# A change to a kernel

A Trainium2 kernel in Tile. Each change is traced through the code before it is run; then its result is given, and at the end why.

## The inputs

From the reference program:

~~~python
D_MODEL = 1024
BATCH = 1
SEQ = 256
DEPTH = 2
D_BRANCH = 512
M_HEADS = 4
M_HEAD_DIM = D_BRANCH // M_HEADS
M_CHUNK = 64
M_CONV = 4
R_BLOCKS = 8
R_BLOCK_DIM = D_BRANCH // R_BLOCKS
R_CONV = 4
R_C = 8.0
A_HEADS = 8
A_HEAD_DIM = D_BRANCH // A_HEADS
IDX_HEADS = 8
IDX_DIM = 64
TOPK_MAX = 256
Q_BLOCK = 128
ROPE_THETA = 10000.0
D_FF = 3 * D_MODEL
FFN_CONV = 3
EPS = 1e-6
IN_SPLITS = (
    2 * D_BRANCH,
    D_BRANCH,
    D_BRANCH,
    M_HEADS,
    M_HEADS,
    D_BRANCH,
    D_BRANCH,
    D_BRANCH,
    D_BRANCH,
    D_BRANCH,
    IDX_HEADS * IDX_DIM,
    IDX_DIM,
    IDX_HEADS,
    3 * D_MODEL,
)
N_IN = sum(IN_SPLITS)
DEPTH_2 = 1
D_MIX = 2 * D_MODEL
D_SSD = D_MIX // 2
D_SC = D_MIX - D_SSD
SSD_HEADDIM = 64
SSD_HEADS = D_SSD // SSD_HEADDIM
SSD_GROUPS = 4
SSD_HPG = SSD_HEADS // SSD_GROUPS
SSD_STATE = 128
SSD_CONV = 4
D_XBC = D_SSD + 2 * SSD_GROUPS * SSD_STATE
CHUNK = 128
SC_GROUPS = 16
SC_CONV = 3
N_META = 16
META_PAD = CHUNK - N_META
def setup_inputs(seed=0):
    out = dict(first_inputs(seed))
    for name, value in second_inputs(seed + 1).items():
        if name != "x":
            out[name + "_2"] = value
    return out
def setup_inputs(seed=0):
    import zlib
    import numpy as np
    out = dict(_drawn_inputs(seed))
    spreads = {}
    factors = {'mlstm_i_bias': 64.0,
     'rglru_b_a': 7.557,
     'rglru_b_x': 3.866,
     'ssd_norm_2': 10.044,
     'sc_norm_2': 11.072,
     'router_group_b_2': 24.818,
     'router_expert_b_2': 39.574,
     'norm_final_2': 8.067,
     'mlstm_conv_b': 2.917,
     'mlstm_norm': 2.784,
     'ssd_conv_b_2': 3.128,
     'norm_ffn_2': 7.451}
    for name, (base, spread) in spreads.items():
        noise = np.random.default_rng([zlib.crc32(name.encode()), seed]).standard_normal(out[name].shape)
        drawn = base * np.exp(spread * noise) if base else spread * noise
        out[name] = __import__('jax').numpy.asarray(drawn.astype(out[name].dtype))
    for name, factor in factors.items():
        out[name] = (out[name] * factor).astype(out[name].dtype)
    return out
~~~

## The kernel

This version passes the check below. Parts that the changes do not touch are left out, as marked.

~~~python
from contextlib import ExitStack
import concourse.bass as bass
import concourse.tile as tile
from concourse import mybir
from concourse._compat import with_exitstack
F32 = mybir.dt.float32
F32R = mybir.dt.float32r
I32 = mybir.dt.int32
BF16 = mybir.dt.bfloat16
AF = mybir.ActivationFunctionType
ALU = mybir.AluOpType
AX = mybir.AxisListType
PSUM = bass.MemoryType.PSUM
T = 256
NM = 16
TT2 = T + NM
D = 1024
KD = 8
# ... lines 19 to 27 left out
def tile_two_blocks(ctx: ExitStack, tc: tile.TileContext, I, out, dbg=None):
    nc = tc.nc
    V, S, G, PE = nc.vector, nc.scalar, nc.gpsimd, nc.tensor
    dbg = dbg or {}
    cp = ctx.enter_context(tc.tile_pool(name="cp", bufs=1))
    pp = ctx.enter_context(tc.tile_pool(name="pp", bufs=4, space=PSUM))
    pb = ctx.enter_context(tc.tile_pool(name="pb", bufs=4, space=PSUM))
    sp = ctx.enter_context(tc.tile_pool(name="sp", bufs=2))
    rings = {"raw": [], "whi": [], "wlo": []}
# ... lines 37 to 50 stand in the diff
        return ring_tile("whi", 1024, F32R), ring_tile("wlo", 1024, F32R)
    def bank():
        return pp.tile([128, 512], F32, name="mm")
    def cbank():
        return pb.tile([128, 512], F32, name="big")
    def long_sum():
        return [cbank().rearrange("p (m t) -> p m t", m=2) for _ in range(4)]
    def dump(name, ap):
        if name in dbg:
# ... lines 60 to 72 stand in the diff
    ld = ld_stack.enter_context(tc.tile_pool(name="ld", bufs=2))
    with tc.tile_pool(name="ini", bufs=1) as ini:
        ji = ini.tile([128, 256], I32, name="ji")
        ident = cp.tile([128, 128], F32, name="ident")
        with tc.high_priority(offset=FIRST):
            G.iota(ji, pattern=[[1, 256]], base=0, channel_multiplier=-1)
            V.tensor_scalar(ident, ji[:, :128], 0.0, None, op0=ALU.is_equal)
        quarter = cp.tile([128, 128], F32, name="quarter")
        V.memset(quarter, 0.25 / D)
# ... lines 82 to 88 left out
        rs = cp.tile([128, TT2], F32, name="rs")
        V.memset(rs[:, 0:NM], 1.0)
        hot = cp.tile([64, 32], F32R, name="hot")
        for b in (0, 32):
            V.tensor_copy(hot[b:b + 32], ident[b:b + 32, b:b + 32])
# ... lines 94 to 96 left out
        V.tensor_scalar(ge, ji, 0.0, None, op0=ALU.is_ge)
# ... lines 98 to 100 left out
        for qt in range(2):
# ... lines 102 to 105 left out
            vis.append(vq)
# ... lines 107 to 111 left out
        PE.matmul(o, lhsT=wh, rhs=xh, start=start, stop=False, skip_group_check=skip)
        PE.matmul(o, lhsT=wh, rhs=xl, start=False, stop=False, skip_group_check=skip)
        PE.matmul(o, lhsT=wl, rhs=xh, start=False, stop=stop, skip_group_check=skip)
    def split(hi, lo, src):
        S.activation(hi, src, AF.Copy)
        V.tensor_tensor(lo, src, hi.bitcast(F32), op=ALU.subtract)
    def split_rows(hl_, src, n):
        S.activation(hl_[0:n], src, AF.Copy)
        V.tensor_tensor(hl_[32:32 + n], src, hl_[0:n].bitcast(F32), op=ALU.subtract)
    def wload(src, a, b):
        raw = raw_tile()
        v = raw[:, :a * b].rearrange("p (a b) -> p a b", a=a)
        with tc.high_priority(offset=AHEAD):
            nc.sync.dma_start(v, src)
        return v
    def wsplit(v, a, b):
        hi, lo = split_tiles()
        h = hi[:, :a * b].rearrange("p (a b) -> p a b", a=a)
        l = lo[:, :a * b].rearrange("p (a b) -> p a b", a=a)
        with tc.high_priority(offset=AHEAD):
            split(h, l, v)
        return h, l
    def cols(w, c0, n, r0=0, k=KD):
        return w[r0:r0 + 128 * k, c0:c0 + n].rearrange("(k p) c -> p k c", p=128)
    def normed(k, n0, n1):
        return hh[:, k, n0:n1], hl[:, k, n0:n1]
    def proj(w, c0, consume, n0=NM, n1=TT2, per_k=None, x=normed, bank=bank):
        raw = wload(cols(w, c0, 256), KD, 256)
        wide = n1 - n0 > T
        if wide:
            outs = [bank()[:, :n1 - n0] for _ in range(2)]
        else:
            ps = bank().rearrange("p (m t) -> p m t", m=2)[:, :, :n1 - n0]
            outs = [ps[:, 0], ps[:, 1]]
        ws = {}
        def step(m, k):
            if m not in ws:
                ws[m] = wsplit(raw[:, :, 128 * m:128 * m + 128], KD, 128)
# ... lines 150 to 168 left out
    def load_few(parts, n):
        raw = raw_tile()[:, :KD * n].rearrange("p (k c) -> p k c", k=KD)
        c = 0
        for w, c0, m in parts:
            nc.sync.dma_start(raw[:, :, c:c + m], cols(w, c0, m))
            c += m
        hi, lo = (t.rearrange("p (k r c) -> p k r c", k=KD, c=n) for t in split_tiles())
        split(hi, lo, raw[:, :, None, :].to_broadcast([128, KD, 128 // n, n]))
        return (hi.rearrange("p k r c -> p k (r c)"), lo.rearrange("p k r c -> p k (r c)"))
    def proj_few(parts, n, n0, n1, x=normed):
        wh, wl = load_few(parts, n)
        ps = bank()[:, :n1 - n0]
# ... lines 181 to 183 left out
    def proj_tok(w, c0, consume):
        ps = [bank(), bank()]
        for c in range(2):
            raw = wload(cols(w, c0, 512, 512 * c, 4), 4, 512)
# ... lines 188 to 198 left out
    def down_step(acc, w2, first, last, rh, rl, done=None):
        raw = wload(w2, 2, 1024)
        ws = [wsplit(raw[:, i:i + 1], 1, 1024) for i in range(2)]
        pairs = [(0, 1), (2, 3), (4, 5), (6, 7)] if last else [range(KD)]
        for p, pair in enumerate(pairs):
# ... lines 204 to 208 left out
            if last:
                if p:
                    done(p - 1)
                xs = X[:, 2 * p:2 * p + 2, NM:]
# ... lines 213 to 216 left out
    def flush(keep=0):
        while len(later) > keep:
            f, *a = later.pop(0)
            f(*a)
    def defer(*call):
        flush()
        later.append(call)
    def defer_more(*call):
        later.append(call)
# ... lines 226 to 236 left out
    def square_sum(ps, lo=NM, hi=TT2, g=None, fast=True):
        n = hi - lo
        sums = []
        def step(k):
            if k % 2 == 0:
                sums.append(sp.tile([128, 2, T], F32, name="sq", bufs=2)[:, :, :n])
            if g is not None:
                S.activation(sums[-1][:, k % 2], X[:, k, lo:hi], AF.Square, scale=g[:, k:k + 1])
            elif k % 2:
                S.activation(sums[-1], X[:, k - 1:k + 1, lo:hi], AF.Square)
            if k % 2 and k > 1:
                V.tensor_tensor(sums[0], sums[0], sums.pop(), op=ALU.add)
# ... lines 249 to 254 left out
    def inv_root_cols(o, v, add=EPS / 4):
        q, z = (sp.tile([128, 2], F32, name=nm)[:, :v.shape[1]] for nm in ("cq", "cz"))
        S.activation(q, v, AF.Sqrt, bias=eps_c[:, 0:1])
        V.reciprocal(o, q)
        V.scalar_tensor_tensor(z, v, add, o, op0=ALU.add, op1=ALU.mult)
        V.tensor_tensor(z, z, q, op=ALU.add)
# ... lines 261 to 266 left out
    def inv_root(o, v, add=EPS / 4, bias=0):
        n = v.shape[1]
        q = sp.tile([128, T], F32, name="rq", bufs=1)[:v.shape[0], :n]
        S.activation(q, v, AF.Ln, bias=eps_c[:v.shape[0], bias:bias + 1])
        S.activation(q, q, AF.Exp, scale=-0.5)
        V.scalar_tensor_tensor(o, v, add, q, op0=ALU.add, op1=ALU.mult)
        V.tensor_tensor(o, o, q, op=ALU.mult)
        V.tensor_scalar(o, o, -0.25, 0.75, op0=ALU.mult, op1=ALU.add)
        V.tensor_tensor(o, o, q, op=ALU.mult)
    def scale_split(g, lo=NM, hi=TT2, ks=range(KD)):
        for k in ks:
            hn = sp.tile([128, T], F32, name="hn", bufs=4)[:, :hi - lo]
            V.scalar_tensor_tensor(hn, X[:, k, lo:hi], g[:, k:k + 1], rs[:, lo:hi], op0=ALU.mult, op1=ALU.mult)
            split(hh[:, k, lo:hi], hl[:, k, lo:hi], hn)
    def scaling(g, k0, n=4):
        def step(k):
            if (k + 1) % (KD // n) == 0:
                scale_split(g, ks=[k0 + k // (KD // n)])
        return step
# ... lines 286 to 299 stand in the diff
                    h, l = self.of(k)
                    g = self.g[:, k:k + 1]
                    S.activation(h, X[:, k, NM:], AF.Copy, scale=g)
                    ins = V.scalar_tensor_tensor(l, X[:, k, NM:], g, h.bitcast(F32), op0=ALU.mult, op1=ALU.subtract)
            return ins
    def conv(o, ps, w, b, taps, n):
        if b is None:
            S.activation(o, ps, AF.Copy, scale=w(taps - 1))
# ... lines 308 to 314 left out
        V.tensor_scalar(s, e, 2.0, None, op0=ALU.add)
        V.reciprocal(s, s)
        V.tensor_tensor(s, s, e, op=ALU.mult)
        V.tensor_tensor(s2, s, s, op=ALU.mult)
# ... lines 319 to 322 left out
        V.scalar_tensor_tensor(o, o, 2.0, s, op0=ALU.mult, op1=ALU.mult)
# ... lines 324 to 326 left out
        V.tensor_tensor(e, e, x, op=ALU.min)
        S.activation(e, e, AF.Exp)
        log1p_small(o, e, (s, s2))
        V.scalar_tensor_tensor(o, x, 0.0, o, op0=ALU.max, op1=ALU.add)
    def load_rows(name, parts, engs):
        n = sum(r for r, _ in parts)
# ... lines 333 to 337 left out
        def to_columns():
            ps = bank()[:, :n]
            PE.transpose(ps, rows[:n], ident[:n, :n])
# ... lines 341 to 343 left out
            for r, _ in parts:
                res.append(pc[:, r0:r0 + r])
# ... lines 346 to 348 left out
    def load_params(name, parts):
        return load_rows(name, parts, (G,))()
# ... lines 351 to 354 left out
    with ld_stack:
        with tc.high_priority(offset=FIRST):
            to_columns = load_rows("pg0", [(8, vec(I["norm_mix"][0])), (1, I["inv_freq"])], (nc.sync, G))
        xtok = [ld.tile([128, D], F32, name="xtok") for _ in range(2)]
# ... lines 359 to 361 left out
        with tc.high_priority(offset=FIRST):
            pos_i = ld.tile([128, T], I32, name="pos_i")
# ... lines 364 to 367 left out
        with tc.high_priority(offset=FIRST):
# ... lines 369 to 390 left out
            for q in range(2):
                for tt in range(2):
                    ps = bank().rearrange("p (m t) -> p m t", m=4)
                    for m in range(4):
                        c = 512 * q + 128 * m
                        PE.transpose(ps[:, m], xtok[tt][:, c:c + 128], ident)
                    xs = X[:, 4 * q:4 * q + 4, NM + 128 * tt:NM + 128 * tt + 128]
                    copies.append(S.activation(xs, ps, AF.Copy) if tt else V.tensor_copy(xs, ps))
# ... lines 399 to 403 left out
        first = ExitStack()
        first.enter_context(tc.issue_after(split_last.ins))
        with first:
            meta = ld.tile([16, D], F32, name="meta")
            G.dma_start(meta, I["meta_tokens_2"])
            ps = bank()[:, :128]
            for k in range(KD):
                PE.transpose(ps[:, 16 * k:16 * k + 16], meta[:, 128 * k:128 * k + 128], ident[:16, :16])
            V.tensor_copy(X[:, :, 0:NM], ps.rearrange("p (k t) -> p k t", k=KD))
    P1 = {}
    def params1(l):
        Q = P1[l] = {}
# ... lines 416 to 422 left out
        for nm in ("mnm", "rba", "rbx"):
            V.tensor_scalar(Q[nm], Q[nm], 0.5, None, op0=ALU.mult)
        ifb = Q["ifb"] = cp.tile([128, 8], F32, name=f"ifb{l}")
        G.dma_start(ifb[:, 0:4], dram(I["mlstm_i_bias"][l], 0, [[0, 128], [1, 4]]))
        G.dma_start(ifb[:, 4:8], dram(I["mlstm_f_bias"][l], 0, [[0, 128], [1, 4]]))
        for t_, nm in (("wa", "rglru_w_a"), ("wx", "rglru_w_x")):
            w_ = Q[t_] = b1.tile([128, 4, 128], F32, name=t_)
            G.memset(w_, 0.0)
            for b in range(2):
                G.dma_start(w_[64 * b:64 * b + 64, :, 64 * b:64 * b + 64],
                            I[nm][l].rearrange("(m b) d e -> b d m e", b=2)[b])
# ... lines 434 to 438 left out
        for nm, f in (("sc_n", -4.0), ("sc_p", 4.0)):
            Q[nm] = b1.tile([128, 4], F32, name=nm)
            V.tensor_scalar(Q[nm], splus, f, None, op0=ALU.mult)
    def block1(l):
# ... lines 443 to 445 left out
        def rope_into(dst, ps, c, s):
            n = ps.shape[1]
            sw = b1.tile([128, 2, T], F32, name="f2", bufs=6)[:, :n]
            for b in range(4):
                a = 32 * (b ^ 1)
                S.activation(sw[32 * b:32 * b + 32], ps[a:a + 32], AF.Copy)
            t1 = b1.tile([128, 2, T], F32, name="f2", bufs=6)[:, :n]
# ... lines 453 to 458 stand in the diff
        warm_root()
        st = bank()[:, :T]
        held = []
        raw = raws["mix"].of
        def q_root():
            total()
            urgent(inv_root)(rs[:, NM:], st)
            V.tensor_tensor(cs_r[:, 0], cos, rs[:, NM:], op=ALU.mult)
            V.tensor_tensor(cs_r[:, 1], sin, rs[:, NM:], op=ALU.mult)
        def rope_raw(dst):
            return lambda ps: rope_into(dst, ps, cs_r[:, 0], cs_r[:, 1])
# ... lines 470 to 472 left out
        with ExitStack() as after_x:
            for ins in copies[-2:] if l == 0 else ():
                after_x.enter_context(tc.issue_after(ins.ins))
            step, total = square_sum(st)
            proj(W, 4616, held.append, per_k=step, x=raw)
        proj(W, 4872, q1_done, per_k=at_step(ROOT_AT, q_root), x=raw)
        ps = proj_few([(W, 5128, 64)], 64, NM, TT2, raw)
        rope_raw(kiT[:, None, :])(ps[:, None, :])
        ps = proj_few([(W, 5192, 8), (W, 2048, 8)], 16, NM, TT2, raw)
        msb = b1.tile([16, T], F32, name="f1", bufs=4)
        V.tensor_tensor(msb, ps[0:16], rs[0:16, NM:], op=ALU.mult)
        proj(W, 3080, rope_raw(aq[:, 0:2]), per_k=scaling(g_mix, 0, 2), x=raw)
        if l == 0:
            params1(0)
        Q = P1[l]
# ... lines 488 to 491 left out
        def index_chain():
            for qt in range(2):
                n = 128 * (qt + 1)
                acc = b1.tile([128, n], F32, name=f"acc{qt}")
                for hp in (0, 2):
                    for j in range(2):
                        hs = slice(64 * j, 64 * j + 64)
                        ps = cbank().rearrange("p (m t) -> p m t", m=2)[:, :, :n]
                        for i in range(2):
                            PE.matmul(ps[:, i], lhsT=qi[hs, hp + i, 128 * qt:128 * qt + 128], rhs=kiT[hs, :n],
# ... lines 502 to 504 left out
                        for i in range(2):
                            h = 2 * (hp + i) + j
                            V.scalar_tensor_tensor(acc, rl[:, i], w8[:, qt, h:h + 1], vis[qt] if h == 0 else acc,
                                                   op0=ALU.mult, op1=ALU.add)
                    if qt == 1 and hp == 0:
# ... lines 510 to 520 left out
                bias.append(bq)
                dump(f"bias{l}{qt}", bq)
                yield
        def attention_chain():
            for qt, h0, nh in ((0, 0, 8), (1, 0, 4), (1, 4, 4)):
# ... lines 526 to 530 left out
                for p in range(0, nh // 2, 2):
                    for j in range(2):
                        hs = slice(64 * j, 64 * j + 64)
                        ps = cbank().rearrange("p (m t) -> p m t", m=2)[:, :, :n]
                        for i in range(2):
                            hp = h0 // 2 + p + i
# ... lines 537 to 542 left out
                nm = b1.tile([128, 8], F32, name="nm", bufs=2)[:, :nh]
# ... lines 544 to 555 left out
                for q in range(2):
# ... lines 557 to 563 left out
                    po = cbank()[:, :64 * len(hs)]
# ... lines 565 to 725 left out
        ra = f4([128, 4, T])
        rt = f4([128, 4, T])
        gr = f4([128, 4, T])
        yBh, yBl = (fp.tile([128, 4, T], F32R, name=nm, bufs=2) for nm in ("yh", "yl"))
        yCh, yCl = (fp.tile([128, 4, T], F32R, name=nm, bufs=2) for nm in ("yh", "yl"))
# ... lines 731 to 744 left out
        def mqk_done(c, ps):
            for j in range(2):
# ... lines 747 to 751 left out
                dst = (mq if m < 4 else mk)[:, m % 4]
# ... lines 753 to 773 left out
        for n, i in enumerate((1, 2, 0)):
# ... lines 775 to 780 left out
                yAh, yAl = (fp.tile([128, 4, T], F32R, name=nm, bufs=2) for nm in ("yh", "yl"))
            yh, yl = ((yAh, yAl), (yBh, yBl), (yCh, yCl))[i]
            for mp in range(4):
# ... lines 784 to 787 left out
                raw = wload(cols(I["w_branch"][l, i], 256 * mp, 256, 0, 4), 4, 256)
# ... lines 789 to 815 left out
        held = []
# ... lines 817 to 829 left out
        def u_done(f, pr, ps):
# ... lines 831 to 838 left out
            (defer if f != 1 else defer_more)(down_step, acc, cols(I["ffn_down"][l], 0, D, 256 * f, 2), f == 0, f == 11, mh, ml, raws["mix"])
        raw = raws["ffn"].of
        proj(Wu, 0, held.append, per_k=step, x=raw)
        proj(Wu, 3072, held.append, per_k=at_step(ROOT_AT, u_root), x=raw)
        for f in range(1, 12):
# ... lines 844 to 849 left out
            if f == 1:
                proj(Wu, 256, g1_done, per_k=scaling(g_ffn, 0), x=raw)
# ... lines 852 to 855 left out
            if f == 1:
                proj(Wu, 3072 + 256, lambda ps: u_done(f, pr, with_root(ps)), per_k=scaling(g_ffn, 4), x=raw)
# ... lines 858 to 866 left out
    def late_params():
        j3 = b1.tile([128, 128], I32, name="f1", bufs=4)
        G.iota(j3, pattern=[[1, 128]], base=0, channel_multiplier=-1)
        V.tensor_scalar(before[:, 0], j3, 0.0, None, op0=ALU.is_gt)
        V.memset(before[:, 1], 1.0)
# ... lines 872 to 877 left out
        for i, nm in enumerate(("dt_bias_2", "A_log_2")):
            G.dma_start(prow2[:, i], dram(I[nm][0], 0, [[0, 128], [1, 16]]))
        for b in range(2):
            G.dma_start(Dcol[64 * b:64 * b + 64], dram(I["D_skip_2"][0], b, [[0, 64], [2, 8]]))
        G.dma_start(rbias[:, 0:4], dram(I["router_group_b_2"][0], 0, [[0, 128], [1, 4]]))
        G.dma_start(rbias[:, 4:20], dram(I["router_expert_b_2"][0], 0, [[0, 128], [1, 16]]))
        G.dma_start(wr[:, :, 0:4], cols(I["router_group_w_2"][0], 0, 4))
        G.dma_start(wr[:, :, 4:20], cols(I["router_expert_w_2"][0], 0, 16))
        V.tensor_tensor(wr, wr, P2["b"][1][:, :, None].to_broadcast([128, KD, 20]), op=ALU.mult)
        g_f1 = P2["b"][0]
        V.tensor_tensor(g_f1e, g_f1, g_f1, op=ALU.mult)
        V.tensor_scalar(g_f1e, g_f1e, EPS, None, op0=ALU.add)
# ... lines 890 to 894 left out
        V.tensor_scalar(g_f1e, g_f1e, 0.5, None, op0=ALU.mult)
        V.tensor_tensor(g12, P2["a"][0], P2["b"][0], op=ALU.mult)
        warm_root()
        ps = bank()[:, :NM]
        step, total = square_sum(ps, 0, NM, fast=False)
        for k in range(KD):
            step(k)
        total()
        inv_root(rs[:, :NM], ps)
        scale_split(P2["a"][0], 0, NM)
        V.memset(rs[:, :NM], 1.0)
    prow2 = cp.tile([128, 2, 16], F32, name="prow2")
    Dcol = cp.tile([128, 8], F32, name="Dcol")
    g12 = cp.tile([128, 8], F32, name="g12")
    g_f1e = cp.tile([128, 8], F32, name="g_f1e")
    rbias = cp.tile([128, 20], F32, name="rbias")
    wr = cp.tile([128, KD, 20], F32, name="wr")
    before = cp.tile([128, 2, 128], BF16, name="before")
    down4 = cp.tile([128, 4], F32, name="down4")
    with c1:
        b1 = c1.enter_context(tc.tile_pool(name="b1", bufs=1, reuse_waits="tile"))
# ... lines 916 to 924 stand in the diff
            return f().rearrange("p (a b c) -> p a b c", a=shape[1], b=shape[2]) if len(shape) == 4 else \
                f()[:, :shape[1] * shape[2]].rearrange("p (a b) -> p a b", a=shape[1])
        for l in range(2):
# ... lines 928 to 936 stand in the diff
    g_f1, g_ffn = P2["b"]
    def roots():
        total()
        urgent(inv_root)(rs[:, NM:], st, EPS * EPS / 4, 1)
        tc.keep_in_program_order(S.activation(na, prow2[:, 1], AF.Exp))
    def residual():
        with tc.issue_after(z_ins[-1].ins):
            inv_root(s1, s1)
        for k in range(KD):
            V.scalar_tensor_tensor(X[:, k, NM:], X[:, k, NM:], g_f1[:, k:k + 1], s1, op0=ALU.mult, op1=ALU.mult)
# ... lines 947 to 952 left out
    Y = b2.tile([128, 16, T], F32, name="Y")
    dtp = b2.tile([128, 3, 16], F32, name="dtp")
    Ar = b2.tile([16, TT2], F32, name="Ar")
    Ak = b2.tile([128, 3, 16], F32, name="Ak")
    xdt = b2.tile([128, 3, D], F32, name="xdt")
    CB = b2.tile([128, 4, 416], F32, name="CB")
    tl = ((0, 128), (128, 256), (256, 272))
    def dt_chain(dts):
        ps = cbank()
        dt = b2.tile([128, 3, 16], F32, name="dt")
        V.memset(dt, 0.0)
        for i, (a, b) in enumerate(tl):
            PE.transpose(ps[:b - a, 16 * i:16 * i + 16], dts[:, a:b], ident[:16, :16])
# ... lines 966 to 974 left out
        ps = cbank()[0:16, :TT2]
        for i, (a, b) in enumerate(tl):
            PE.transpose(ps[:, a:b], dA[:b - a, i], ident[:b - a, :b - a])
        V.tensor_tensor_scan(Ar, ps, zero[0:16].to_broadcast([16, TT2]), 0.0, op0=ALU.add, op1=ALU.add)
        split_rows(rows2, Ar[:, NM:], 16)
        yield
        ps = cbank()
        for i, (a, b) in enumerate(tl):
            PE.transpose(ps[:b - a, 16 * i:16 * i + 16], Ar[:, a:b], ident[:16, :16])
# ... lines 984 to 986 left out
    def cb_chain():
        yield
        for g in range(4):
            ps = cbank()
            PE.matmul(ps[:, 0:256], lhsT=B2[:, g, 0:128], rhs=C2_[:, g, 16:272], start=True, stop=True)
            PE.matmul(ps[:, 256:400], lhsT=B2[:, g, 128:256], rhs=C2_[:, g, 128:272], start=True, stop=True)
            PE.matmul(ps[0:16, 400:416], lhsT=B2[:, g, 256:272], rhs=C2_[:, g, 256:272], start=True, stop=True)
            S.activation(CB[:, g, 0:400], ps[:, 0:400], AF.Copy, scale=0.25)
            S.activation(CB[0:16, g, 400:416], ps[0:16, 400:416], AF.Copy, scale=0.25)
            if g % 2:
                yield
    def xdt_chain():
        for q in range(2):
# ... lines 1000 to 1006 stand in the diff
            yield
    def ssd_decay(m):
        es = []
        for h in (2 * m, 2 * m + 1):
            ab = cbank()[:, :T]
            PE.matmul(ab, lhsT=hot[:, h:h + 1].to_broadcast([64, 128]), rhs=rows2, start=True, stop=True)
            e = b2.tile([128, 416], F32, name="se", bufs=4)
# ... lines 1014 to 1023 left out
            es.append(e)
        return es
    def ssd_chain():
        es = ssd_decay(0)
        yield
        for m in range(8):
            nxt = ssd_decay(m + 1) if m < 7 else None
            po = cbank()[:, :T]
            for i, (a, b) in enumerate(tl):
                c0, q0 = (0, 256, 400)[i], (0, 112, 240)[i]
                for j in range(2):
# ... lines 1035 to 1041 stand in the diff
        y = b2.tile([128, TT2], F32, name="cy", bufs=3)
# ... lines 1043 to 1049 stand in the diff
    held = []
    def sc_units(c):
        x = normed if c else raws["mix"].of
        gcs = [b2.tile([128, 258], F32, name="gc", bufs=3) for _ in range(2)]
        def c_done(m, ps):
            if c == 0:
                held.append(ps)
            elif c == 1:
                V.tensor_tensor(gcs[m], ps, rs[:, 14:], op=ALU.mult)
            else:
                S.activation(gcs[m], ps, AF.Copy)
        proj(W, 4112 + 256 * c, c_done, 14, TT2, (step, scaling(g12, 4), None, None)[c],
             raws["mix"].of if c < 2 else normed, cbank if c == 1 else bank)
        yield
        def h_done(m, ps):
            if c == 0 and len(held) < 4:
                held.append(ps)
# ... lines 1067 to 1073 left out
            y = Y[:, 8 + mm_]
            S.activation(y, gc[:, 2:258], AF.Copy, scale=xcw[:, 16 + mm_:17 + mm_])
# ... lines 1076 to 1078 left out
        proj(W, 5136 + 256 * c, h_done, 14, TT2, at_step(ROOT_AT, roots) if c == 0 else None, x)
        yield
        def b_done(ps):
            o = Y[:, 8 + 2 * c:10 + 2 * c]
            if c == 0:
                for m in range(2):
                    h_done(m, held[2 + m])
                V.tensor_tensor(o, o, rs[:, None, NM:].to_broadcast([128, 2, T]), op=ALU.mult)
            V.tensor_tensor(o, o, ps, op=ALU.mult)
        if c == 0:
            proj(W, 3088, b_done, per_k=scaling(g12, 0), x=x, bank=cbank)
        else:
            proj(W, 3088 + 256 * c, b_done)
        yield
# ... lines 1093 to 1099 stand in the diff
    V.memset(zw[0:64, 1, 32:33], 1.0 / 64)
    V.memset(zw[64:128, 1, 33:34], 1.0 / 64)
    m_a = b2.tile([128, 416], F32, name="m_a")
    ji2 = b2.tile([128, 416], I32, name="ji2")
    G.iota(ji2[:, 0:256], pattern=[[1, 256]], base=NM, channel_multiplier=-1)
    G.iota(ji2[:, 256:400], pattern=[[1, 144]], base=0, channel_multiplier=-1)
    G.iota(ji2[:, 400:416], pattern=[[1, 16]], base=0, channel_multiplier=-1)
    tc.keep_in_program_order(V.tensor_scalar(m_a, ji2, 0.0, None, op0=ALU.is_ge))
# ... lines 1108 to 1110 left out
    ps = cbank()[:, :T]
    step, total = square_sum(ps, fast=False)
    for k in range(KD):
        step(k)
    total()
    S.activation(s1, ps, AF.Copy)
    xbc(6)
    ps = proj_few([(W, 3072, 16)], 16, 0, TT2)
    dts = b2.tile([16, TT2], F32, name="dts")
    S.activation(dts, ps[0:16], AF.Copy)
    xbc(7)
    dtc = dt_chain(dts)
    chains.append(dtc)
    chains.append(cb_chain())
# ... lines 1125 to 1128 left out
    chains.append(xdc)
    for n, _ in enumerate(u for c in (1, 2, 3) for u in (sc1 if c == 1 else sc_units(c))):
        tick()
        if n == 1:
# ... lines 1133 to 1135 left out
            chains.append(ssc)
# ... lines 1137 to 1142 left out
    def group_stat(ms, rg, ssd):
        st = bank()[0:32, :T]
        for i, m in enumerate(ms):
            sq = sp.tile([128, 2, T], F32, name="sq", bufs=2)[:, 0]
            S.activation(sq, Y[:, m], AF.Square)
# ... lines 1148 to 1150 left out
        S.activation(r, st, AF.Sqrt, bias=epsg[:, ssd:ssd + 1])
        V.reciprocal(r, r)
        split_rows(rg, r, 32)
    def norm_out(p, n, rg):
        yh = b2.tile([128, 2, T], F32R, name="mh", bufs=2)
        yl = b2.tile([128, 2, T], F32R, name="ml", bufs=2)
        for j in range(2):
            m = 2 * p + j
            rb = bank()[:, :T]
            if m < 8:
                PE.matmul(rb, lhsT=hot[:, m // 2:m // 2 + 1].to_broadcast([64, 128]), rhs=rg, start=True, stop=True)
            else:
                PE.matmul(rb, lhsT=hot64[:, 128 * (m - 8):128 * (m - 8) + 128], rhs=rg, start=True, stop=True)
            g = ssn[:, m:m + 1] if m < 8 else scn[:, m - 8:m - 7]
            V.scalar_tensor_tensor(Y[:, m], Y[:, m], g, rb, op0=ALU.mult, op1=ALU.mult)
        split(yh, yl, Y[:, 2 * p:2 * p + 2])
        defer(down_step, acc, cols(I["w_out_2"][0], 0, D, 256 * p, 2), n == 0, n == 7, yh, yl, router_sums)
    router = {}
    def router_sums(p):
# ... lines 1170 to 1172 left out
        for k in (2 * p, 2 * p + 1):
            sq = sp.tile([128, 2, T], F32, name="sq", bufs=2)[:, 0]
            S.activation(sq, X[:, k, NM:], AF.Square)
            for tt in range(2):
                ts = slice(NM + 128 * tt, NM + 128 * tt + 128)
                PE.matmul(router["pr"][:, tt], lhsT=X[:, k, ts], rhs=wr[:, k],
                          start=k == 0 and tt == 0, stop=k == KD - 1, skip_group_check=True)
            for tt in range(2):
                PE.matmul(router["st"][:, tt:tt + 1], lhsT=sq[:, 128 * tt:128 * tt + 128], rhs=quarter[:, 0:1],
                          start=False, stop=k == KD - 1, skip_group_check=True)
    z_ins = []
    def z_done(c, ps):
        o = b2.tile([128, 2, T], F32, name="zs", bufs=2)
        z_ins.append(S.activation(o, ps, AF.Tanh, scale=0.5))
        V.scalar_tensor_tensor(o, o, 1.0, ps, op0=ALU.add, op1=ALU.mult)
        y = Y[:, 2 * c:2 * c + 2]
        V.tensor_tensor(y, y, o, op=ALU.mult)
    rgs = [b2.tile([64, T], F32R, name=f"rg{i}") for i in range(2)]
    for c in range(4):
        if c == 2:
            finish(ssc)
        proj(W, 256 * c, lambda ps: z_done(c, ps))
        tick()
        if c == 0:
            group_stat(range(8, 16), rgs[0], 0)
# ... lines 1198 to 1203 stand in the diff
            residual()
    warm_root(AF.Sqrt)
    group_stat(range(8), rgs[1], 1)
    for n, p in enumerate((0, 1, 2, 3)):
        norm_out(p, n + 4, rgs[1])
    flush()
# ... lines 1210 to 1229 stand in the diff
                ps = bank()
                for i in range(4):
                    PE.transpose(ps[:, 128 * i:128 * i + 128], X[:, 4 * q + i, NM + 128 * tt:NM + 128 * tt + 128], ident)
                split(uh[:, tt, cs], ul[:, tt, cs], ps)
                if keep:
                    S.activation(xtok[:, tt, cs], ps, AF.Copy)
        return uh, ul
    rc = b3.tile([128, 2], F32, name="rc")
    inv_root_cols(rc, router["st"])
    lg = b3.tile([128, 2, 20], F32, name="lg")
    for tt in range(2):
        V.scalar_tensor_tensor(lg[:, tt], router["pr"][:, tt], rc[:, tt:tt + 1], rbias, op0=ALU.mult, op1=ALU.add)
    r1 = b3.tile([128, 8, 2], F32, name="r1")
    r4 = b3.tile([128, 8, 2, 4], F32, name="r4")
# ... lines 1244 to 1252 left out
    goh = b3.tile([128, 2, 4], F32, name="goh")
    goh16 = b3.tile([128, 2, 4], BF16, name="goh16")
    V.tensor_reduce(r1[:, 0], gl, axis=AX.X, op=ALU.max)
    first_max((goh16, goh), gl, r1[:, 0])
    ps = cbank()
    PE.matmul(ps[:, 0:4], lhsT=before[:, 0], rhs=goh16[:, 0], start=True, stop=True)
    PE.matmul(ps[:, 4:8], lhsT=before[:, 0], rhs=goh16[:, 1], start=True, stop=False)
    PE.matmul(ps[:, 4:8], lhsT=before[:, 1], rhs=goh16[:, 0], start=False, stop=True)
    rank = b3.tile([128, 2], F32, name="rank")
    far = b3.tile([128, 2], F32, name="far")
    column_of = b3.tile([128, 2, 2], F32, name="column_of")
# ... lines 1264 to 1266 left out
    V.tensor_scalar(far, rank, 128.0, 4096.0, op0=ALU.is_ge, op1=ALU.mult)
    V.tensor_tensor(column_of[:, 0], r1[:, 6], far, op=ALU.add)
    V.tensor_scalar(far, rank, 128.0, 4096.0, op0=ALU.is_lt, op1=ALU.mult)
    V.scalar_tensor_tensor(column_of[:, 1], r1[:, 6], -128.0, far, op0=ALU.add, op1=ALU.add)
    def router_rest():
        ps = bank()
        PE.matmul(ps[0:1, 0:4], lhsT=before[:, 1, 0:1], rhs=goh16[:, 0], start=True, stop=False)
        PE.matmul(ps[0:1, 0:4], lhsT=before[:, 1, 0:1], rhs=goh16[:, 1], start=False, stop=True)
# ... lines 1275 to 1302 left out
    cw = b3.tile([128, 2, 5], F32, name="cw")
    V.tensor_copy(cw[:, :, 4:5], rc[:, :, None])
    most = b3.tile([1, 1], F32, name="most")
    mosti = b3.tile([1, 1], I32, name="mosti")
    big = [[cbank() for _ in range(2)] for _ in range(2)]
    def mm3_tok(o, xh, xl, wh, wl, start, stop):
        PE.matmul(o, lhsT=xh, rhs=wh, start=start, stop=False)
        PE.matmul(o, lhsT=xl, rhs=wh, start=False, stop=False)
        PE.matmul(o, lhsT=xh, rhs=wl, start=False, stop=stop)
    def groups_in(p):
        sel = [b3.tile([128, 512], F32R, name="sel", bufs=2) for _ in range(2)]
        for tt in range(2):
            V.tensor_scalar(sel[tt], column, column_of[:, p, tt:tt + 1], None, op0=ALU.is_equal)
        uh, ul = tokens(p == 0)
        xh, xl = (b3.tile([128, KD, 512], F32R, name=nm) for nm in ("xh", "xl"))
        for k in range(KD):
            ps = bank()
            for tt in range(2):
                for u in (uh, ul):
                    PE.matmul(ps, lhsT=u[:, tt, 128 * k:128 * k + 128], rhs=sel[tt],
                              start=tt == 0 and u is uh, stop=tt == 1 and u is ul)
            S.activation(xh[:, k], ps, AF.Copy, scale=g_ffn[:, k:k + 1])
            V.scalar_tensor_tensor(xl[:, k], ps, g_ffn[:, k:k + 1], xh[:, k].bitcast(F32), op0=ALU.mult, op1=ALU.subtract)
        return xh, xl, sel
    def group_weights(g, sel):
        selt = b3.tile([128, T], F32R, name="selt", bufs=2)
        cs = b3.tile([128, 5], F32, name="cs", bufs=2)
        pt = bank()
        one = [s[:, 128 * g:128 * g + 128].bitcast(F32) for s in sel]
        for tt in range(2):
            PE.transpose(pt[:, 128 * tt:128 * tt + 128], one[tt], ident)
        for tt in range(2):
            PE.matmul(pt[:, 256:261], lhsT=one[tt], rhs=cw[:, tt], start=tt == 0, stop=tt == 1)
        S.activation(selt, pt[:, :T], AF.Copy)
# ... lines 1337 to 1339 left out
    def expert_down(acc, e, hth, htl):
        for c in range(2):
            raw = wload(cols(I["expert_w_down_2"][0, e], 0, D, 256 * c, 2), 2, 1024)
            for i in range(2):
                k = 2 * c + i
                wh, wl = wsplit(raw[:, i:i + 1], 1, 1024)
# ... lines 1346 to 1349 left out
    def group_out(acc, selt):
        yh = b3.tile([128, D], F32R, name="yh")
        yl = b3.tile([128, D], F32R, name="yl")
        for q in range(2):
            cs = slice(512 * q, 512 * q + 512)
            split(yh[:, cs], yl[:, cs], acc[q])
        for q in range(2):
            cs = slice(512 * q, 512 * q + 512)
            for tt in range(2):
                ps = bank()
                ts = slice(128 * tt, 128 * tt + 128)
                PE.matmul(ps, lhsT=selt[:, ts], rhs=yh[:, cs], start=True, stop=False)
                PE.matmul(ps, lhsT=selt[:, ts], rhs=yl[:, cs], start=False, stop=True)
                V.tensor_tensor(xtok[:, tt, cs], xtok[:, tt, cs], ps, op=ALU.add)
    after = []
    def moe_pass(p):
# ... lines 1366 to 1371 stand in the diff
                cs, selt = gws
            acc = big[g % 2]
            for j in range(4):
                e = 4 * g + j
                pair = []
                for nm in ("expert_w_gate_2", "expert_w_up_2"):
                    ps = bank()
                    for c in range(2):
                        raw = wload(cols(I[nm][0, e], 0, 512, 512 * c, 4), 4, 512)
                        for i in range(2):
                            wh, wl = wsplit(raw[:, 2 * i:2 * i + 2], 2, 512)
                            for kk in range(2):
                                k = 4 * c + 2 * i + kk
                                mm3_tok(ps, xh[:, k, gs], xl[:, k, gs], wh[:, kk], wl[:, kk], k == 0, k == KD - 1)
                    pair.append(ps)
                flush()
                later.extend(after)
                after.clear()
# ... lines 1390 to 1392 left out
                a = b3.tile([128, 512], F32, name="a", bufs=2)
# ... lines 1394 to 1396 left out
                for k in range(4):
                    PE.transpose(pt[:, 128 * k:128 * k + 128], a[:, 128 * k:128 * k + 128], ident)
                hth = b3.tile([128, 4, 128], F32R, name="hth", bufs=2)
                htl = b3.tile([128, 4, 128], F32R, name="htl", bufs=2)
                split(hth, htl, pt.rearrange("p (k c) -> p k c", k=4))
                later.append((expert_down, acc, e, hth, htl))
                if g == 3 and j == 2:
                    g_fin[:] = [raw_tile()[:, :D]]
                    G.dma_start(g_fin[0], dram(I["norm_final_2"], 0, [[0, 128], [1, D]]))
                if j == 3:
                    after.append((group_out, acc, selt))
# ... lines 1408 to 1410 left out
        later.extend(after)
        after.clear()
        flush()
    fs = b3.tile([128, 2, 3], F32, name="fs")
    rf = b3.tile([128, 2], F32, name="rf")
    def last_norm():
        warm_root(AF.Sqrt)
        y = [b3.tile([128, D], F32, name=nm) for nm in ("yh", "yl")]
        for q in range(2):
            cs = slice(512 * q, 512 * q + 512)
            for tt in range(2):
                sq = b3.tile([128, 512], F32, name="a", bufs=2)
# ... lines 1423 to 1426 left out
        for tt in range(2):
            for q in range(2):
                cs = slice(512 * q, 512 * q + 512)
                if q:
                    S.activation(y[tt][:, cs], y[tt][:, cs], AF.Copy, scale=rf[:, tt:tt + 1])
# ... lines 1432 to 1452 left out
def kernel(**inputs):
# ... lines 1454 to 1465 left out
    for i, (shape, dtype) in enumerate(_OUTS):
        dt = _mybir.dt.from_np(_np.dtype(dtype))
        outs.append(nc.dram_tensor(f"out_{i}_dram", shape, dt, kind="ExternalOutput").ap())
# ... lines 1469 to 1472 left out
~~~

## The check

Each version is built for the chip and then run in the instruction-level simulator with its race detector on. The run must end, and the outputs must be finite and agree with the reference within bounds. A version can fail by a data race, a semaphore race, a deadlock, NaN or inf, wrong values, a read of memory that it has not written, or a refusal by the build. The simulator fills memory that was never written with NaN and refuses most reads of bytes that still belong to an earlier tile. Tile gives a tile its slot at its first write; tiles of one tag take their slots in the order in which the code first writes them, while other ready work may be reordered; a deadlock over slots is found when the kernel is built.

## Change 1, to the kernel above

~~~diff
--- before.py
+++ after.py
@@ -37,14 +37,17 @@
     def open_ring(stack, name, raw, split):
         pool = stack.enter_context(tc.tile_pool(name=name, bufs=1, reuse_waits="tile"))
         for tag, n in (("raw", raw), ("whi", split), ("wlo", split)):
-            rings[tag] += [(pool, name + tag, n)] * n
+            def take(cols_, dt, name=name + tag, n=n):
+                return pool.tile([128, cols_], dt, name=name, bufs=n)
+            rings[tag] += [take] * n
+    def widen_ring(pool, name, n):
+        def take(cols_, dt):
+            return pool.tile([128, KD * TT2], dt, name=name, bufs=n)[:, :cols_]
+        rings["raw"] += [take] * n
     def ring_tile(tag, cols_, dt):
-        pool, name, n = rings[tag].pop(0)
-        rings[tag].append((pool, name, n))
-        return pool.tile([128, cols_], dt, name=name, bufs=n)
-    def close_ring(name):
-        for tag in rings:
-            rings[tag] = [r for r in rings[tag] if r[1] != name + tag]
+        take = rings[tag].pop(0)
+        rings[tag].append(take)
+        return take(cols_, dt)
     def raw_tile():
         return ring_tile("raw", 2048, F32)
     def split_tiles():
@@ -60,13 +63,11 @@
             nc.sync.dma_start(dbg[name], ap)
     X = cp.tile([128, KD, TT2], F32, name="X")
     open_ring(ctx, "ra", 3, 4)
-    c0 = ExitStack()
-    hp_ = c0.enter_context(tc.tile_pool(name="hp", bufs=1))
-    hh = hp_.tile([128, KD, TT2], F32R, name="hh")
-    hl = hp_.tile([128, KD, TT2], F32R, name="hl")
-    rw = c0.enter_context(tc.tile_pool(name="rw", bufs=4, reuse_waits="tile"))
-    def raw4(dt=F32):
-        return rw.tile([128, 4 * TT2], dt, name="rw")
+    hp_ = ctx.enter_context(tc.tile_pool(name="hp", bufs=1, reuse_waits="tile"))
+    hh, hl = (hp_.tile([128, KD * TT2], F32R, name=nm).rearrange("p (k t) -> p k t", k=KD) for nm in ("hh", "hl"))
+    rw = ctx.enter_context(tc.tile_pool(name="rw", bufs=2, reuse_waits="tile"))
+    def raw8(dt=F32, n=TT2):
+        return rw.tile([128, KD * TT2], dt, name="rw")[:, :KD * n].rearrange("p (k t) -> p k t", k=KD)
     c1 = ExitStack()
     c1p = c1.enter_context(tc.tile_pool(name="c1p", bufs=1))
     ld_stack = ExitStack()
@@ -286,14 +287,12 @@
     class RawSplit:
         def __init__(self, g, before=0):
             self.g, self.lo = g, NM - before
-            self.h, self.l = ([raw4(F32R)[:, :4 * (T + before)].rearrange("p (k t) -> p k t", k=4)
-                               for _ in range(2)] for _ in range(2))
+            self.h, self.l = (raw8(F32R, T + before) for _ in range(2))
             if before:
-                for q in range(2):
-                    for dst, src in ((self.h, hh), (self.l, hl)):
-                        S.activation(dst[q][:, :, :before], src[:, 4 * q:4 * q + 4, self.lo:NM].bitcast(F32), AF.Copy)
+                for dst, src in ((self.h, hh), (self.l, hl)):
+                    S.activation(dst[:, :, :before], src[:, :, self.lo:NM].bitcast(F32), AF.Copy)
         def of(self, k, n0=NM, n1=TT2):
-            return tuple(r[k // 4][:, k % 4, n0 - self.lo:n1 - self.lo] for r in (self.h, self.l))
+            return tuple(r[:, k, n0 - self.lo:n1 - self.lo] for r in (self.h, self.l))
         def __call__(self, p):
             with tc.high_priority(offset=URGENT):
                 for k in (2 * p, 2 * p + 1):
@@ -453,6 +452,7 @@
             V.tensor_tensor(t1, ps, c[:, None, :].to_broadcast([128, n, T]), op=ALU.mult)
             V.tensor_tensor(sw, sw, s[:, None, :].to_broadcast([128, n, T]), op=ALU.mult)
             V.tensor_tensor(dst, t1, sw, op=ALU.add)
+        halves.clear()
         fours[:] = [f5] * 5 + [r4_] * 4
         qi = f4([128, 4, T])
         aq = f4([128, 4, T])
@@ -916,9 +916,12 @@
         fp = c1.enter_context(tc.tile_pool(name="fp", bufs=5, reuse_waits="tile"))
         def f5():
             return fp.tile([128, 4 * T], F32, name="f4")
+        halves, fours = [], []
         def r4_():
-            return raw4()[:, :4 * T]
-        fours = []
+            if not halves:
+                w = raw8().rearrange("p k t -> p (k t)")
+                halves.extend((w[:, :4 * T], w[:, 4 * TT2:4 * TT2 + 4 * T]))
+            return halves.pop(0)
         def f4(shape):
             f = fours.pop(0)
             fours.append(f)
@@ -928,9 +931,8 @@
             block1(l)
             if "stop" in dbg and dbg["stop"] == l:
                 return
-    c3 = ctx.enter_context(ExitStack())
     c2 = ExitStack()
-    open_ring(c3, "rb", 2, 0)
+    open_ring(ctx, "rb", 2, 0)
     b2 = c2.enter_context(tc.tile_pool(name="b2", bufs=1, reuse_waits="tile"))
     W = I["w_in_2"][0]
     g_mix, scv, sbv, ssn, xcw, scn = P2["a"]
@@ -1000,7 +1002,7 @@
             for i, (a, b) in enumerate(tl):
                 ps = cbank()[:b - a]
                 for m in range(4):
-                    PE.transpose(ps[:, 128 * m:128 * m + 128], xs2[q][:, m, a:b], ident)
+                    PE.transpose(ps[:, 128 * m:128 * m + 128], xs2[:, 4 * q + m, a:b], ident)
                 V.tensor_tensor(xdt[:b - a, i, 512 * q:512 * q + 512].rearrange("p (h d) -> p h d", d=64),
                                 ps.rearrange("p (h d) -> p h d", d=64),
                                 dtp[:b - a, i, 8 * q:8 * q + 8][:, :, None].to_broadcast([b - a, 8, 64]), op=ALU.mult)
@@ -1035,7 +1037,7 @@
                     h = 2 * m + j
                     PE.matmul(po[64 * j:64 * j + 64, q0:T], lhsT=xdt[:b - a, i, 64 * h:64 * h + 64],
                               rhs=es[j][:b - a, c0:c0 + T - q0], start=i == 0, stop=i == 2, skip_group_check=True)
-            V.scalar_tensor_tensor(Y[:, m], xs2[m // 4][:, m % 4, NM:], Dcol[:, m:m + 1], po, op0=ALU.mult, op1=ALU.add)
+            V.scalar_tensor_tensor(Y[:, m], xs2[:, m, NM:], Dcol[:, m:m + 1], po, op0=ALU.mult, op1=ALU.add)
             es = nxt
             yield
     def xbc_done(m, ps):
@@ -1043,7 +1045,7 @@
         conv(y, ps, lambda tap: scv[:, 16 * tap + m:16 * tap + m + 1], sbv[:, m:m + 1], 4, TT2)
         th = b2.tile([128, TT2], F32, name="cth", bufs=2)
         S.activation(th, y, AF.Tanh, scale=0.5)
-        dst = xs2[m // 4][:, m % 4] if m < 8 else (B2[:, m - 8] if m < 12 else C2_[:, m - 12])
+        dst = xs2[:, m] if m < 8 else (B2[:, m - 8] if m < 12 else C2_[:, m - 12])
         V.scalar_tensor_tensor(dst, th, 1.0, y, op0=ALU.add, op1=ALU.mult)
     def xbc(c):
         proj(W, 1024 + 256 * c, lambda m, ps: xbc_done(2 * c + m, ps), 0, TT2, plain if c == 4 else None)
@@ -1093,7 +1095,8 @@
     sc0, sc1 = sc_units(0), sc_units(1)
     for u in (sc0, sc0, sc0, sc1):
         next(u)
-    B2, C2_, *xs2 = (raw4().rearrange("p (k t) -> p k t", k=4) for _ in range(4))
+    BC, xs2 = raw8(), raw8()
+    B2, C2_ = BC[:, 0:4], BC[:, 4:8]
     zw = b2.tile([128, 2, 64], F32, name="zw")
     tc.keep_in_program_order(V.memset(zw, 0.0))
     V.memset(zw[:, 0, 32:33], 1.0 / 256)
@@ -1198,6 +1201,8 @@
         if c == 2:
             acc = long_sum()
             norm_out(4, 0, rgs[0])
+    widen_ring(hp_, "hh", 1)
+    widen_ring(hp_, "hl", 1)
     for n, p in enumerate((5, 6, 7)):
         norm_out(p, n + 1, rgs[0])
         if n == 1:
@@ -1210,20 +1215,16 @@
     dump("Y", Y)
     dump("xm2", X)
     c2.close()
-    close_ring("rb")
-    c3.close()
-    c0.close()
-    c3 = ctx.enter_context(ExitStack())
-    open_ring(c3, "rc", 6, 1)
-    b3 = c3.enter_context(tc.tile_pool(name="b3", bufs=1, reuse_waits="tile"))
+    open_ring(ctx, "rc", 0, 1)
+    b3 = ctx.enter_context(tc.tile_pool(name="b3", bufs=1, reuse_waits="tile"))
     xtok = b3.tile([128, 2, D], F32, name="xtok3")
     g_fin = []
     j5 = b3.tile([128, 512], I32, name="a", bufs=2)
     G.iota(j5, pattern=[[1, 512]], base=-512, channel_multiplier=0)
-    column = b3.tile([128, 512], F32, name="column")
+    column = b3.tile([128, D], F32, name="yh")[:, :512]
     V.tensor_copy(column, j5)
     def tokens(keep):
-        uh, ul = (ring_tile("raw", 2048, F32R).rearrange("p (a d) -> p a d", a=2) for _ in range(2))
+        uh, ul = (raw8(F32R, T).rearrange("p (a k) t -> p a (k t)", a=2) for _ in range(2))
         for q in range(2):
             cs = slice(512 * q, 512 * q + 512)
             for tt in range(2):
@@ -1366,6 +1367,7 @@
         xh, xl, sel = groups_in(p)
         if p == 0:
             router_rest()
+            widen_ring(rw, "rw", 2)
         for g in range(4):
             gs = slice(128 * g, 128 * g + 128)
             if g:
~~~

### Trace

**Step 1. The hunks.**
- `open_ring`, `widen_ring`, `ring_tile`: ring entries become `take` closures; `widen_ring` adds whole `[128, KD * TT2]` tiles of another pool to the "raw" ring; `close_ring` goes.
- `hp_`, `rw` move to `ctx`; "rw" becomes 2 slots of 8 x 272 words instead of 4 of 4 x 272; `hh`, `hl` become 2-D tiles viewed as 3-D.
- `RawSplit`: one tile each for high and low.
- `halves.clear()` and `r4_`: two halves are cut from one `raw8`.
- "rb" opens on `ctx`; `c3` goes.
- `xs2`, `BC`: indexing with one `m`.
- `widen_ring(hp_, "hh", 1)` and "hl" after the z loop.
- Ring "rc" has 0 raw and 1 split; `b3` is on `ctx`; `column` moves to tag "yh" of `b3`; `tokens` uses `raw8`.
- `widen_ring(rw, "rw", 2)` in `moe_pass` when `p == 0`.

**Step 2. Ring closures.** Does the loop's late binding make every entry use the last tag? `def take(cols_, dt, name=name + tag, n=n)` freezes name and count at definition, and `pool` is one value per call. With `n = 0`, as for "rc" raw, `[take] * 0` adds nothing. `rings[tag].pop(0)` then `append(take)` rotates as before. A widened take returns `[:, :cols_]` of 2176 columns; the callers ask for at most 2048. Names bind correctly.

**Step 3. `RawSplit` and the 3-D views.** `raw8(F32R, T + before)` gives `[:, :KD*n]` as (8, n). For n = 256 that is 2048 of 2176 columns; `before` can be at most 16, since the tile holds 272. `of(k, n0, n1)` indexes `[:, k, n0 - lo : n1 - lo]`; with `before = 0`, lo = 16, so k = 7, n1 = 272 ends at column 256. The copy `S.activation(dst[:, :, :before], src[:, :, self.lo:NM]...)` has matching shapes and reads `hh` columns up to 16. These are written by `scale_split(P2["a"][0], 0, NM)` in `late_params`; where that call stands against the second block's `RawSplit` is left out in part. The extents agree.

**Step 4. `r4_`.** First call: `halves` is empty, a `raw8` is taken, halves start at 0 and 1088, each 1024 wide, so they end at 1024 and 2112 of 2176 and do not overlap. The second call pops the second half. Four `r4_` entries in `fours` use two tiles. Could a half left from the first layer be used in the second layer? `halves.clear()` drops it before `fours[:] = ...`. Two tiles in two slots need the mix `RawSplit` tiles released; their readers are the early projections with `x=raw`. The number of `f4` calls and where `raws["ffn"]` is made stand in left-out lines, so the slot order inside `block1` stays open here.

**Step 5. `BC`, `xs2`.** `B2, C2_ = BC[:, 0:4], BC[:, 4:8]`; `xbc_done` writes `xs2[:, m]` for m < 8, `B2[:, m - 8]` for 8..11 and `C2_[:, m - 12]` for 12..15. Readers: `xs2[:, 4 * q + m, a:b]` with q = 1, m = 3 gives 7; `Y` uses `xs2[:, m, NM:]`. Every index matches the former `m // 4, m % 4`. The two tiles follow the two tiles of the second block's `raws["mix"]`; `sc_units(0)` reads those through three `next(sc0)`, and the one `next(sc1)` starts with `raws["mix"].of` only for `c < 2`, also before the new tiles are made. Their readers therefore precede the new first writes.

**Step 6. Widening with `hh`, `hl`.** A raw tile in tag "hh" may be written once every reader of `hh` is traced and finished. Is `hh` read after the widening? `normed` serves `proj`, whose last printed call is `proj(W, 256 * c, ...)` for c = 3, just before. `norm_out` uses `Y`, and the MoE uses `xh`, `xl`. Both tiles have 2176 words, the slot size is unchanged, and the new tile's first write waits for the old one's release.

**Step 7. `tokens` and the "rw" ring.** `raw8(F32R, T)` is (128, 8, 256); `"(a k) t -> p a (k t)"` with a = 2 gives (128, 2, 1024), contiguous, as `split(uh[:, tt, cs], ...)` with 512 columns requires. For p = 0, `uh`, `ul` take the two slots after `BC`, `xs2` release. Weight loads join that tag only after `groups_in(0)`, whose matmuls are the last readers of `uh`, `ul`. For p = 1 `tokens` takes the slots back after the weight splits. The tag's order stays consistent.

**Step 8. `column` in tag "yh".** `b3.tile([128, D], F32, name="yh")` takes the tag's single slot, since `b3` has `bufs=1`, at `V.tensor_copy(column, j5)`. Who reads it? Only `groups_in(p)`: `V.tensor_scalar(sel[tt], column, column_of[:, p, tt:tt + 1], ...)`. That runs for p = 0 and again for any p = 1. A second pass is evident: `column_of[:, 1]` is filled for ranks of 128 and over, `tokens(p == 0)` and `if p == 0:` distinguish the passes. The calling lines are left out.

Who else takes the tag? `group_out` makes `yh = b3.tile([128, D], F32R, name="yh")`. In pass 0, for g = 0, j = 3, `after.append((group_out, acc, selt))`; at g = 1 it enters `later` and is flushed. Its first write, in `split(yh[:, cs], ...)`, needs `column` released. The release depends on all accessors of `column`, which include pass 1's reads.

**Step 9. Can pass 1's reads run ahead to free it?** They write `sel`, tag "sel", `bufs=2`; pass 0 holds both slots until `group_weights(g, sel)` has read them for g = 3. `group_weights` writes `selt` with `bufs=2`: the tile for g = 2 needs that of g = 0 released, whose last reader is `group_out` of g = 0, at `lhsT=selt[:, ts]`. So the chain is:
- `yh` of group 0 waits for `column`;
- `column` waits for pass 1's `sel` writes;
- these wait for pass 0's group 3 weights;
- these need group 2's `selt` and then group 3's, and so wait for `group_out` of group 0, which waits for `yh`.

That closes a cycle. A conditional around pass 1 would make it firmer, as an If body cannot interleave with instructions outside it. Formerly `column` had its own tag, so no such edge existed. Could `column` be kept as a stale view instead? Slot allocation is by release, so the builder would stop rather than hand over the bytes.

**Step 10. Remaining places.** `last_norm` also takes "yh". The 2-D `column` slice `[:, :512]` matches `j5`. Space: the rings grow by reuse while `column`'s 2 KiB and the six "rc" raw tiles go; the total cannot be formed from printed lines.

**Step 11. Weighing.** The indices, views and widened rings hold as printed. The fault is `column` sharing the one-slot tag "yh" while pass 1 still reads it after pass 0's `group_out` must take the slot. It holds on every schedule and should show while the kernel is built, as a deadlock over slots. The doubt is only in the unprinted calls of `moe_pass` and in block 1's unprinted slot order.

Verdict before the run: it deadlocks (chance of passing: 7 in 100).

### Result

The version deadlocked.

~~~text
DeadlockException: Deadlock detected!
Tile yh_15519 (needed by I-15521, InstActivation from kernel.py::117) is waiting for a slot of tag 'yh' (without tag= or offset=, a tile's tag is its name) of pool 'b3' (bufs=1); all of that tag's slots are held by yh_14542.
Tile rcwhi_15667 (needed by I-15669, InstActivation from kernel.py::117) is waiting for a slot of tag 'rcwhi' (without tag= or offset=, a tile's tag is its name) of pool 'rc' (bufs=1); all of that tag's slots are held by rcwhi_15610.
Tile rawhi_15655 (needed by I-15657, InstActivation from kernel.py::117) is waiting for a slot of tag 'rawhi' (without tag= or offset=, a tile's tag is its name) of pool 'ra' (bufs=4); all of that tag's slots are held by rawhi_15600, rawhi_15622, rawhi_15632, rawhi_15645.
Tile raraw_15865 (needed by I-15866, InstDMACopy from kernel.py::126) is waiting for a slot of tag 'raraw' (without tag= or offset=, a tile's tag is its name) of pool 'ra' (bufs=3); all of that tag's slots are held by raraw_15643, raraw_15665, raraw_15799.
Tile rbraw_15922 (needed by I-15923, InstDMACopy from kernel.py::126) is waiting for a slot of tag 'rbraw' (without tag= or offset=, a tile's tag is its name) of pool 'rb' (bufs=2); all of that tag's slots are held by rbraw_15687, rbraw_15709.
Tile hh_15967 (needed by I-15968, InstDMACopy from kernel.py::126) is waiting for a slot of tag 'hh' (without tag= or offset=, a tile's tag is its name) of pool 'hp' (bufs=1); all of that tag's slots are held by hh_15754.
Tile hl_15989 (needed by I-15990, InstDMACopy from kernel.py::126) is waiting for a slot of tag 'hl' (without tag= or offset=, a tile's tag is its name) of pool 'hp' (bufs=1); all of that tag's slots are held by hl_15776.
Tile rw_16046 (needed by I-16047, InstDMACopy from kernel.py::126) is waiting for a slot of tag 'rw' (without tag= or offset=, a tile's tag is its name) of pool 'rw' (bufs=2); all of that tag's slots are held by rw_15821, rw_15843.
[cut]
~~~

## Trying a fix

Steps 8 and 9 found it: yh_15519, `group_out`'s first tile, waits in `b3` (bufs=1) for yh_14542, which is `column`. The message is cut. Building `column` afresh in `groups_in` ends each hold within its pass and keeps the sharing that saves 2 KiB.

~~~diff
--- before.py
+++ after.py
@@ -1220,8 +1220,4 @@
     xtok = b3.tile([128, 2, D], F32, name="xtok3")
     g_fin = []
-    j5 = b3.tile([128, 512], I32, name="a", bufs=2)
-    G.iota(j5, pattern=[[1, 512]], base=-512, channel_multiplier=0)
-    column = b3.tile([128, D], F32, name="yh")[:, :512]
-    V.tensor_copy(column, j5)
     def tokens(keep):
         uh, ul = (raw8(F32R, T).rearrange("p (a k) t -> p a (k t)", a=2) for _ in range(2))
@@ -1312,4 +1308,8 @@
         PE.matmul(o, lhsT=xh, rhs=wl, start=False, stop=stop)
     def groups_in(p):
+        j5 = b3.tile([128, 512], I32, name="a", bufs=2)
+        G.iota(j5, pattern=[[1, 512]], base=-512, channel_multiplier=0)
+        column = b3.tile([128, D], F32, name="yh")[:, :512]
+        V.tensor_copy(column, j5)
         sel = [b3.tile([128, 512], F32R, name="sel", bufs=2) for _ in range(2)]
         for tt in range(2):
~~~

Each `column` is now read only by the two `sel` writes of its own pass, before that pass's `group_out`; pass 1's copy follows pass 0's last flush. No tag grows, so the space total stays. The risks are a left-out reader of `column`, and a second slot fault among the widened rings that this one hid. The raw ring keeps nine entries, and eight loads follow `g_fin`, so that hold should still fit. Chance of passing: 80 in 100.

The patched version passed the check.

The pass confirms that `column`'s hold across passes was the fault; the patched version was not run on a chip. The patch cures it and keeps the shared tag "yh". It gives up a single build: `j5` and `column` are made again in each pass. A tag of its own would also free "yh", at 2 KiB. The run did not test the `g_fin` count alone; its eight loads are those left in the same pass, on the printed lines.

## Why change 1 failed

A tile's slot is released only after all of the tile's accessors, in whichever pass they stand; the rule comes from the builder, which allocates slots while it orders the instructions. Before the change `column` had a tag of its own, so it could stay live through both passes while `group_out` took and released "yh" group by group.

On a chip. The build stops while the instructions are being ordered, so no program exists and nothing reaches a chip.

The trace in hindsight. The verdict before the run was right. Steps 8 and 9 decided it: one slot for "yh", a reader of `column` in pass 1, and `group_out` between them.

One link of step 9 does not hold as written. It says that the group 3 reads of `sel` need the `selt` tiles. In `group_weights` those reads are the transposes and matmuls into `pt`, a `bank()` tile, and the later `S.activation(selt, pt[:, :T], AF.Copy)` is what needs a `selt` slot. The link back is the tag of `bank()`. `group_out` of group 0 makes four `bank()` tiles, and their first writes are matmuls that read `yh` and so wait for it. Tiles of one tag are first written in code order, so every later `bank()` tile, group 3's `pt` among them, stands behind these four. The message does not name that link, but it fits it: the split tiles that it shows as held carry higher numbers than yh_15519.

Step 4 rested on left-out lines, and so did the calls of `moe_pass` in step 8. The patched version still has the widened rings, `RawSplit`, the `r4_` halves and `xs2`, and it passed, which settles for the check the doubts of steps 3, 4 and 10.

To carry over. When a tile written once is moved into a single-slot tag, list every later reader of it and every later tile of that tag; if a reader stands after the tag's next tile in the code, in a later pass or in the same one, and cannot run ahead of that tile's work, the slot can never be freed.
